# A change to a kernel

A Trainium2 kernel in Tile. Each change is traced through the code before it is run; then its result is given, and at the end why.

## The inputs

From the reference program:

~~~python
D_MODEL = 1024
BATCH = 1
SEQ = 256
DEPTH = 1
GRID_W = 64
CTX_LEN = 256
N_DIR = 2
CONV_K = 5
CHUNK = 64
EPS = 1e-6
FFN_RES = 0.5
D_FF = 2816
GDN_HEADS = 8
GDN_DK = 128
GDN_DV = 128
GDN_QK = GDN_HEADS * GDN_DK
GDN_V = GDN_HEADS * GDN_DV
MB_INNER = 2 * D_MODEL
MB_HEADDIM = 64
MB_HEADS = MB_INNER // MB_HEADDIM
MB_GROUPS = 2
MB_HPG = MB_HEADS // MB_GROUPS
MB_STATE = 128
MB_XBC = MB_INNER + 2 * MB_GROUPS * MB_STATE
IN_SIZES = (2 * GDN_QK + GDN_V, GDN_V, N_DIR * GDN_HEADS, N_DIR * GDN_HEADS, MB_INNER, MB_XBC, N_DIR * MB_HEADS, 2 * D_MODEL)
D_IN = 2 * GDN_QK + 2 * GDN_V + 2 * N_DIR * GDN_HEADS + MB_INNER + MB_XBC + N_DIR * MB_HEADS + 2 * D_MODEL
kernel_name = "hybrid_gdn_ssd_macaron_prefix"
_first_inputs = setup_inputs
_narrow_inputs = setup_inputs
~~~

The reference program's inputs, by name, type and shape:

~~~text
x: float32 [1, 256, 1024]
c: float32 [1, 1024]
ctx: float32 [1, 256, 1024]
c_ctx: float32 [1024]
w_ada: float32 [1, 1024, 9216]
b_ada: float32 [1, 9216]
norm_g: float32 [1, 3, 1024]
ffn_w_gu: float32 [1, 2, 1024, 5632]
ffn_w_down: float32 [1, 2, 2816, 1024]
w_in: float32 [1, 1024, 10848]
gdn_conv_w: float32 [1, 5, 3072]
gdn_A_log: float32 [1, 2, 8]
gdn_dt_bias: float32 [1, 2, 8]
gdn_norm_g: float32 [1, 128]
mb_conv_w: float32 [1, 5, 2560]
mb_conv_b: float32 [1, 2560]
mb_A_log: float32 [1, 2, 32]
mb_dt_bias: float32 [1, 2, 32]
mb_D: float32 [1, 32]
mb_norm_g: float32 [1, 2048]
w_branch_gdn: float32 [1, 1024, 1024]
w_branch_mb: float32 [1, 2048, 1024]
w_out: float32 [1, 1024, 1024]
final_g: float32 [1024]
~~~

## The kernel

This version passes the check below. Parts that the changes do not touch are left out, as marked.

~~~python
from contextlib import ExitStack
import concourse.bass as bass
import concourse.tile as tile
from concourse import mybir
F32 = mybir.dt.float32
F32R = mybir.dt.float32r
AF = mybir.ActivationFunctionType
ALU = mybir.AluOpType
AX = mybir.AxisListType
PSUM = bass.MemoryType.PSUM
DRAM = bass.MemoryType.DRAM
P = 128
D = 1024
KD = 8
NL = 256
NT = 512
FF = 2816
MF = 22
EPS = 1e-6
TF = (2, 3, 0, 1)
TB = (3, 2, 1, 0)
S4 = 16
BANKS = dict(mm=2, tr=1, ch=2, sd=1, mg=2)
NRAW, NHI, NLO = 3, 3, 3
TAGS = dict(tA=4, tS=3, tL=2, tM=2, tZ=2)
T4 = 2
NCV = 2
POOLC = lambda t, s: s == 1
ZLO = ("pool",)
PLAN = """9/block_decay 10/k9 5/elim 13/dts 19/g5 20/v2 g10 v7 13/chain_start m0 s0 m1 s1 m2 m3 22/q9 B_part x17 lat_h C_part
    30/zB5 zA9 g17 chain_out 13/s2 s3 15/ssd_pre h40 50/y0 51/gdn_out 52/y1 70/mb_out"""
NG = 5
GQ = 0
SSE = "gvg"
EST = ("t4", "tt")
XDT = "c4"
YOT = "tS"
XWT = "tA"
SSX = "vvvv"
SSY = "vv"
ZK = ()
ZV = 9
L2T = ('ch', 'tr')
GRT = ('c4', 'tt')
BG = (3, 0, 3)
WLO = ("dve", "dve")
TC_KW = dict(schedule_with_timeline_sim=True)
CHUNKS = ((8, 8, 4, 2), (6, 6, 6, 4))
PASSES = (((0, 8), (8, 8), (16, 4), (20, 2)), ((0, 6), (6, 6), (12, 6), (18, 4)))
SQE = "gvgv"
NF = 3
KLO = ("pool", "pool")
KSP = 4
NQ = 0
KCV = ("tt", 4)
PGT = ("sd",)
L2B = ("tr",)
KL = ("pool",)
GL = ("dve",)
MDE = "gv"
ADA_PE = [(0, 0), (1, 0), (2, 0)]
ADA_G = [(1, 1), (3, 0), (4, 1), (5, 0), (6, 1), (7, 0)]
def body(tc, I, out, dbg=None):
    nc = tc.nc
    with ExitStack() as ctx:
        Kernel(tc, ctx, I, out, dbg).run()
class Ks:
    def __init__(self, kern, nk, n, name, dt=F32R, lazy=False, tag="s4"):
        w = min(nk, 1024 // n)
        self.new = lambda: (kern.s4 if tag == "s4" else kern.tt)([P, w, n], name, dt)
        self.t = [None if lazy else self.new() for _ in range(-(-nk // w))]
        self.w = w
    def __getitem__(self, k):
        if self.t[k // self.w] is None:
            self.t[k // self.w] = self.new()
        return self.t[k // self.w][:, k % self.w]
class Packed:
    def __init__(self, t):
        self.t = t
    def __getitem__(self, k):
        j = k // 2
        return self.t[j // 2 * 2][:, k % 2, NL * (j % 2):NL * (j % 2) + NL]
class Ring:
    def __init__(self, kern, nslots, name, tag="s4"):
        if tag == "s4":
            t = [kern.s4([P, 2, 512], f"{name}{i}") for i in range(nslots)]
        else:
            t = [kern.tp.tile([P, 2, 512], F32, tag=tag, bufs=nslots, name=f"{name}{i}") for i in range(nslots)]
        self.b = [x[:, j] for x in t for j in range(2)]
        self.i = 0
    def __call__(self, shape=None):
        a = self.b[self.i % len(self.b)]
        self.i += 1
        if shape is None:
            return a
        if len(shape) == 2:
            return a[:, 0:shape[1]]
        return a[:, 0:shape[1] * shape[2]].rearrange("p (a b) -> p a b", a=shape[1])
class Kernel:
    def __init__(self, tc, ctx, I, out, dbg):
        self.tc, self.nc, self.I, self.out = tc, tc.nc, I, out
        self.dbg = dbg or (lambda name, ap: None)
        pool = lambda name, bufs=1, **kw: ctx.enter_context(tc.tile_pool(name=name, bufs=bufs, **kw))
# ... lines 104 to 113 left out
    def const(self, shape, name, dt=F32):
        return self.cp.tile(shape, dt, name=name)
    def load_const(self, name, shape, bcast=False):
        t = self.const(shape, name)
        src = self.I[name]
        self.nc.scalar.dma_start(t, src.to_broadcast(shape) if bcast else src)
        return t
    def s4(self, shape, name, dt=F32):
        return self.sp.tile(shape, dt, tag="s4", bufs=S4, name=name)
    def prio(self, p):
        self.tc.cur_priority = 1000000 * p
    def t4(self, shape, name, dt=F32, bufs=3):
        return self.tp.tile(shape, dt, tag="t4", bufs=T4, name=name)
    def t2(self, shape, name, dt=F32, tag="tA"):
        return self.tp.tile(shape, dt, tag=tag, bufs=TAGS[tag], name=name)
    def mmp(self, shape=(P, 512), name="acc"):
        return self.pm.tile(list(shape), F32, tag="mm", bufs=BANKS["mm"], name=name)
    def mm4(self, i, shape=(P, 512), name="acc"):
        return self.mmp(shape, name) if i % 4 < 2 else self.smp(shape, name, "mg")
    def smp(self, shape=(P, 512), name="psx", tag="tr"):
        return self.ps.tile(list(shape), F32, tag=tag, bufs=BANKS[tag], name=name)
    def unit(self, src, eng="dve", ahead=True, slots=None):
        nc = self.nc
        n = src.shape[-1]
        keep, self.tc.cur_priority = self.tc.cur_priority, self.wprio if ahead else self.tc.cur_priority
        raw = self.raw([P, n], "raw")
        (nc.gpsimd if eng == "pool" and GQ else nc.sync).dma_start(raw, src)
        if slots:
            hi, lo = slots([P, n], "whk", F32R), slots([P, n], "wlk", F32R)
        else:
            hi = self.wp.tile([P, n], F32R, tag="whi", bufs=NHI, name="whi")
            lo = self.wp.tile([P, n], F32R, tag="wlo", bufs=NLO, name="wlo")
        nc.scalar.copy(hi, raw)
        eng = nc.gpsimd if eng == "pool" else nc.vector
        eng.tensor_tensor(lo, raw, hi.bitcast(F32), op=ALU.subtract)
        if ahead:
# ... lines 150 to 152 left out
    def raw(self, shape, name):
        return self.wp.tile(shape, F32, tag="raw", bufs=NRAW, name=name)
    def mm3(self, acc, wh, wl, xh, xl, start, stop):
        mm = self.nc.tensor.matmul
        mm(acc, wh, xh, start=start, stop=False)
        mm(acc, wh, xl, start=False, stop=False)
        mm(acc, wl, xh, start=False, stop=stop)
    def run(self):
        self.prio(1)
        self.setup()
        h = self.norm_h(0, NT, self.ada_first())
        self.ffn(0, h, NT, self.ada_rest())
        self.mixer(self.norm_h(1, NT))
        self.ffn(1, self.norm_h(2, NL), NL, None)
        self.final()
    def setup(self):
        nc, I = self.nc, self.I
# ... lines 170 to 193 left out
        def tri(name, op, sign):
            t = self.const([P, P], name)
            nc.gpsimd.affine_select(out=t, in_=ones, pattern=[[-sign, P]], base=0, channel_multiplier=sign,
                                    compare_op=op, fill=0.0)
            return t
        self.ident = tri("ident", ALU.is_equal, 1)
# ... lines 200 to 202 left out
    def ada_col(self, w, s, out, pool=False):
        if pool:
            pr = self.t4([P, D], "adap")
            self.nc.gpsimd.tensor_tensor(pr, w, self.cs[s], op=ALU.mult)
            self.nc.scalar.activation(pr, pr, AF.Copy, accum_out=out)
            return
        self.nc.vector.tensor_tensor_reduce(
            out=self.junk, in0=w, in1=self.cs[s], scale=1.0, scalar=0.0,
            op0=ALU.mult, op1=ALU.add, accum_out=out)
    def ada_first(self):
        nc, V = self.nc, self.nc.vector
# ... lines 214 to 217 left out
        def load():
            k = len(loads)
            if k < KD:
                loads.append(Ks(self, 2, D, "wada", F32))
                for c in range(2):
                    nc.sync.dma_start(loads[k][c], self.I["wada01"][k, c])
# ... lines 224 to 249 left out
        def gen():
            for t in range(16, 72):
                w = self.raw([P, D], "wadat")
                nc.sync.dma_start(w, self.I["wadaT"][t - 16])
                for s in range(2 if t < 40 else 1):
                    self.ada_col(w, s, self.ada[s][:, t:t + 1], POOLC(t, s))
                if t in (23, 39, 47, 71):
                    lo = {23: 16, 39: 24, 47: 40, 71: 48}[t]
                    for s in range(2 if t < 40 else 1):
                        a = self.ada[s][:, lo:t + 1]
                        nc.vector.tensor_tensor(a, a, self.b_ada[:, lo:t + 1], op=ALU.add)
                yield
        return gen()
    def rsqrt(self, out, in_, scale, eps):
        self.nc.vector.tensor_scalar(out=out, in0=in_, scalar1=scale, scalar2=eps, op0=ALU.mult, op1=ALU.add)
        mh = self.mhalf
        if len(out.shape) == 3:
            mh = mh.rearrange("p (a o) -> p a o", o=1)
        self.nc.gpsimd.tensor_tensor(out, out, mh.to_broadcast(list(out.shape)), op=ALU.pow)
# ... lines 269 to 304 left out
        pr = self.smp([P, nt * P], "psr", tag)
# ... lines 306 to 308 left out
    def mod_cols(self, i, n):
        ns = n // NL
        sc = self.const([P, KD, ns], f"sc{i}")
        sh = self.const([P, KD, ns], f"sh{i}")
        for s in range(ns):
            a = self.ada[s]
            self.nc.vector.scalar_tensor_tensor(out=sc[:, :, s], in0=a[:, 24 * i + 8:24 * i + 16], scalar=1.0,
                                                in1=self.norm_g[:, i], op0=ALU.add, op1=ALU.mult)
            self.nc.vector.tensor_copy(sh[:, :, s], a[:, 24 * i:24 * i + 8])
        for k in range(KD):
            yield sc[:, k], sh[:, k]
# ... lines 320 to 343 left out
    def all_h(self, gen):
        for hH, hL, k, cols in gen:
            pass
        return hH, hL
    def ffn(self, i, hg_, n, bg):
        nc, I = self.nc, self.I
# ... lines 350 to 366 left out
        for ch in CHUNKS[i]:
# ... lines 368 to 397 left out
            for k0, nk in ((k0, nk) for k0, nk in PASSES[i] if m0 <= k0 < m0 + ch):
                units = {}
                for grp in ([(1,), (0,)] if nk == 2 else [tuple(range(len(streams)))]):
                    g0, g1 = NL * grp[0], NL * grp[-1] + NL
                    for t in range(8 * nk):
# ... lines 403 to 409 left out
                        if k == 0:
                            acc = self.mm4(self.na, [P, g1 - g0])
                            self.na += 1
                        sl = slice((t % 8) * P, (t % 8) * P + P)
                        a = k0 - m0 + k
                        self.mm3(acc, wh[:, sl], wl[:, sl], aH[a][:, g0:g1], aL[a][:, g0:g1], k == 0, k == nk - 1)
# ... lines 416 to 424 left out
    def final(self):
        nc = self.nc
        fg = self.load_const("final_g", [P, KD])
        r = self.rstd_rows((0,), "rstdf")
        for k in range(KD):
            nc.scalar.activation(self.x[0][k], self.x[0][k], AF.Copy, scale=fg[:, k:k + 1])
        for j in range(4):
            y = self.t2([P, 2, NL], "y")
            nc.vector.tensor_tensor(y, self.x[0].t[j // 2][:, 2 * (j % 2):2 * (j % 2) + 2],
                                    r.rearrange("p (o n) -> p o n", o=1).to_broadcast([P, 2, NL]), op=ALU.mult)
            (nc.sync, nc.scalar)[j % 2].dma_start(self.out[:, 2 * j:2 * j + 2], y)
    def proj(self, name, u, hH, hL, n, lo="pool"):
        wh, wl = self.unit(self.I[name][u], lo)
        acc = self.mmp([P, n])
        for k in range(KD):
            sl = slice(k * P, k * P + P)
            self.mm3(acc, wh[:, sl], wl[:, sl], hH[k][:, 0:n], hL[k][:, 0:n], k == 0, k == KD - 1)
        return acc
    def conv_silu(self, acc, n, cw, outt=None, bias=None, cv=None):
        nc = self.nc
        R = n // 64
# ... lines 446 to 464 left out
    def mixer(self, hg):
        nc, I = self.nc, self.I
        wu = [self.abd_unit()] + [self.unit(I["wk"][h], KLO[h], slots=(self.c4, self.t4)[h]) for h in range(2)]
        accs = [self.mmp([96, NT]), self.mmp(), self.smp(name="acc", tag="mg")]
        late = []
        for hH, hL, k, cols in hg:
            for i, ((wh, wl), a) in enumerate(zip(wu, accs)):
                w = a.shape[0]
                sl = slice(k * w, k * w + w)
                arg = (a[:, cols], wh[:, sl], wl[:, sl], hH[k][:, cols], hL[k][:, cols], k == 0, k == KD - 1)
                if cols.start == 0 and k >= KSP:
# ... lines 476 to 481 left out
        self.xsd = self.dp.tile([P, KD, NL], F32, name="xsd")
# ... lines 483 to 490 left out
        G = dict(k=k, g=g, zB=zB, zA=zA, v=self.values(), x=self.xs_gen(), q=self.q_gen(), h=self.ssd_all())
        T = {}
# ... lines 493 to 507 left out
            else:
                getattr(self, a)()
        for q in G.values():
            assert next(q, 0) == 0
        self.prio(80)
    def mix_setup(self):
        nc, V = self.nc, self.nc.vector
        self.ncb = self.ne = 0
        self.cbuf = [self.const([P, 8, 68], f"cbuf{i}") for i in range(2)]
        for b in self.cbuf:
            nc.gpsimd.memset(b, 0.0)
        self.cwg = self.load_const("cwg", [P, 24, 5])
        self.cwm = self.load_const("cwm", [P, 20, 5])
        self.cbias = self.load_const("cbm", [P, 20])
        for t in (self.cwg, self.cwm, self.cbias):
            V.tensor_scalar(out=t, in0=t, scalar1=0.5, scalar2=None, op0=ALU.mult)
        self.mbd = self.load_const("mbD", [P, 32], True)
        self.mbg = self.load_const("mbg", [P, 16])
        self.sgn = self.load_const("sgn", [P, 1])
        self.gng = self.load_const("gng", [P, 1])
        V.tensor_scalar(out=self.gng, in0=self.gng, scalar1=0.5, scalar2=None, op0=ALU.mult)
        dt = lambda shape, name: self.dp.tile(shape, F32, name=name)
        self.gsd = dt([64, P], "gsd")
        self.asd = dt([P, P], "asd")
        self.ksc = dt([4, P, 8, P], "ksc")
        self.kTsc = dt([4, P, 8, P], "kTsc")
        self.vsc = dt([4, P, 8, P], "vsc")
        self.xsc = dt([4, P, 2048], "xsc")
        self.gsc = dt([16, P, NL], "gsc")
        self.zAsc = dt([8, P, NL], "zAsc")
        self.zsc = dt([2, 4, P, 512], "zsc")
        self.Gsd = dt([8, 4, P, P], "Gsd")
        self.Tsd = dt([P, 2, 32, 32], "Tsd")
    def abd_unit(self):
        nc = self.nc
        keep, self.tc.cur_priority = self.tc.cur_priority, self.wprio
        raw = self.raw([P, KD * 96], "rawabd")
        nc.sync.dma_start(raw, self.I["wabd"])
        wh = self.wp.tile([P, KD * 96], F32R, tag="whi", bufs=NHI, name="whabd")
        nc.scalar.copy(wh, raw)
        wl = self.wp.tile([P, KD * 96], F32R, tag="wlo", bufs=NLO, name="wlabd")
        nc.gpsimd.tensor_tensor(wl, raw, wh.bitcast(F32), op=ALU.subtract)
        self.wprio = self.tc.cur_priority
        self.tc.cur_priority = keep
        return wh, wl
    def softplus(self, sp, e, z2, x):
        nc, V = self.nc, self.nc.vector
        V.tensor_scalar(out=e, in0=x, scalar1=-1.0, scalar2=None, op0=ALU.mult)
        V.tensor_tensor(e, e, x, op=ALU.min)
        nc.scalar.activation(e, e, AF.Exp)
        V.tensor_scalar(out=sp, in0=e, scalar1=2.0, scalar2=None, op0=ALU.add)
        V.reciprocal(sp, sp)
        V.tensor_tensor(e, e, sp, op=ALU.mult)
        V.tensor_tensor(z2, e, e, op=ALU.mult)
        V.tensor_scalar(out=sp, in0=z2, scalar1=1.0 / 17, scalar2=None, op0=ALU.mult)
        for q in (15, 13, 11, 9, 7, 5, 3):
            V.scalar_tensor_tensor(out=sp, in0=sp, scalar=1.0 / q, in1=z2, op0=ALU.add, op1=ALU.mult)
        V.scalar_tensor_tensor(out=sp, in0=sp, scalar=1.0, in1=e, op0=ALU.add, op1=ALU.mult)
        V.tensor_scalar(out=x, in0=x, scalar1=0.0, scalar2=None, op0=ALU.max)
        V.scalar_tensor_tensor(out=sp, in0=sp, scalar=2.0, in1=x, op0=ALU.mult, op1=ALU.add)
    def abdt(self, acc):
        nc, V, I = self.nc, self.nc.vector, self.I
        C = self.const
        mm = nc.tensor.matmul
        ct = self.t2([96, NT], "abdc", tag="tM")
        nc.scalar.copy(ct, acc)
        pab = self.smp([P, 4, 96], "pab", "sd")
        for t in range(4):
            nc.tensor.transpose(pab[:, t], ct[:, t * P:t * P + P], self.ident[0:96, 0:96])
        ab = self.t2([P, 96], "abias", tag="tS")
        nc.scalar.dma_start(ab, I["abias"].to_broadcast([P, 96]))
        alog = self.alog = C([P, 80], "alogs")
        al = self.t2([P, 80], "alog", tag="tS")
        nc.scalar.dma_start(al, I["alog"].to_broadcast([P, 80]))
        ab3 = ab.rearrange("p (o c) -> p o c", o=1)
        xab = self.t2([P, 4, 32], "xab", tag="tS")
        V.tensor_tensor(xab, pab[:, :, 0:32], ab3[:, :, 0:32].to_broadcast([P, 4, 32]), op=ALU.add)
        xdt = self.xdt = C([P, 4, 64], "dt")
        V.tensor_tensor(xdt, pab[:, :, 32:96], ab3[:, :, 32:96].to_broadcast([P, 4, 64]), op=ALU.add)
        nc.scalar.activation(alog, al, AF.Exp)
        V.tensor_scalar(out=alog, in0=alog, scalar1=-1.0, scalar2=None, op0=ALU.mult)
        gb = self.t2([P, 4, 64], "gb", tag="tL")
        gc = gb[:, 0].rearrange("p (t u) -> p t u", t=4)
        nbt = self.nbt = C([P, 4, 16], "nbt")
        bt = self.bt = C([P, 4, 16], "bt")
        nc.scalar.activation(bt, xab[:, :, 16:32], AF.Exp, scale=-1.0)
        sp = self.t2([P, 4, 16], "spa", tag="tM")
        self.softplus(sp, C([P, 4, 16], "spe"), C([P, 4, 16], "spz"), xab[:, :, 0:16])
        g = C([P, 4, 16], "g16")
        V.tensor_tensor(g, sp, alog[:, 0:16].rearrange("p (o c) -> p o c", o=1).to_broadcast([P, 4, 16]), op=ALU.mult)
        V.tensor_scalar(out=bt, in0=bt, scalar1=1.0, scalar2=None, op0=ALU.add)
        V.reciprocal(bt, bt)
        V.tensor_scalar(out=nbt, in0=bt, scalar1=-1.0, scalar2=None, op0=ALU.mult)
        for i in (2, 3):
            V.tensor_copy(gb[:, i].rearrange("p (t u) -> p t u", t=4), nbt)
        pc = self.smp([P, 2, 4, 16], "pcs", "mg")
        for d, tri in enumerate((self.UT, self.LT)):
            mm(pc[:, 0, :, 8 * d:8 * d + 8], tri, g[:, :, 8 * d:8 * d + 8], start=True, stop=True)
        mm(pc[:, 1], self.ones, g, start=True, stop=True)
        V.tensor_copy(gc, pc[:, 0])
        V.tensor_copy(gb[:, 1], gb[:, 0])
        pr = self.smp([P, 2, P], "prow", "mg")
        for i in range(2):
            nc.tensor.transpose(pr[:, i], gb[:, 2 * i:2 * i + 2].rearrange("p a b -> p (a b)"), self.ident)
        rows = self.t2([64, P], "rows", tag="tL")
        nc.scalar.copy(rows, pr[0:64, 0])
        nc.scalar.dma_start(self.gsd, rows)
        self.gn, self.nb = C([P, 64], "gn"), C([P, 64], "nb")
        for hb in range(2):
            hs = slice(hb * 64, hb * 64 + 64)
            V.tensor_scalar(out=self.gn[hs], in0=pr[hs, 0, hs], scalar1=self.sgn[hs], scalar2=None, op0=ALU.mult)
            V.tensor_copy(self.nb[hs], pr[hs, 1, hs])
        self.gcA = C([P, 4, 16], "gcA")
        V.tensor_copy(self.gcA, gc)
        gc = self.gcA
        ngc = self.ngc = C([P, 4, 16], "ngc")
        V.tensor_scalar(out=ngc, in0=gc, scalar1=-1.0, scalar2=None, op0=ALU.mult)
        neg = self.neg = C([P, 4, 16], "neg")
        nc.scalar.activation(neg, gc, AF.Exp)
        V.tensor_scalar(out=neg, in0=neg, scalar1=-1.0, scalar2=None, op0=ALU.mult)
        wk = self.wk = C([P, 4, 16], "wk")
        V.tensor_tensor(wk, pc[:, 1], gc, op=ALU.subtract)
        nc.scalar.activation(wk, wk, AF.Exp)
        V.tensor_tensor(wk[:, :, 8:16], wk[:, :, 8:16], bt[:, :, 8:16], op=ALU.mult)
        egt = self.egt = C([P, 4, 16], "egt")
        nc.scalar.activation(egt, pc[:, 1], AF.Exp)
    def dts(self):
        nc, V = self.nc, self.nc.vector
        C = self.const
        mm = nc.tensor.matmul
        x = self.t2([P, 4, 64], "dtx", tag="tZ")
        e = self.t2([P, 4, 64], "dte", tag="tZ")
        z2 = self.t2([P, 4, 64], "dtz", tag="tL")
        V.tensor_copy(x, self.xdt)
        dt = self.dt = self.xdt
        self.softplus(dt, e, z2, x)
        g = self.t2([P, 4, 64], "dtg", tag="tL")
        V.tensor_tensor(g, dt, self.alog[:, 16:80].rearrange("p (o c) -> p o c", o=1).to_broadcast([P, 4, 64]), op=ALU.mult)
        pc = self.smp([P, 2, 4, 64], "pcd", "mg")
        for d, tri in enumerate((self.UT, self.LT)):
            mm(pc[:, 0, :, 32 * d:32 * d + 32], tri, g[:, :, 32 * d:32 * d + 32], start=True, stop=True)
        mm(pc[:, 1], self.ones, g, start=True, stop=True)
        gc = self.gc = C([P, 4, 64], "gc")
        V.tensor_copy(gc, pc[:, 0])
        gt = self.gt = C([P, 4, 64], "gt")
        V.tensor_copy(gt, pc[:, 1])
        pr = self.smp([P, P], "prow", "mg")
        nc.tensor.transpose(pr, gc[:, 0:2].rearrange("p t c -> p (t c)"), self.ident)
        rw = self.t2([P, P], "rows_a", tag="tL")
        nc.scalar.copy(rw, pr)
        nc.scalar.dma_start(self.asd, rw)
    def l2(self, src, n, dst, scale, eps, tags=("tr", "tr"), buf=None):
        nc, V = self.nc, self.nc.vector
        nt = n // P
        pv = self.smp([P, nt, P], "l2t", tags[0])
        for t in range(nt):
            nc.tensor.transpose(pv[:, t], src[:, t * P:t * P + P], self.ident)
        sq = buf([P, nt, P]) if buf else self.t2([P, nt, P], "l2q")
        nc.scalar.activation(sq, pv, AF.Square)
        r = self.tp.tile([P, nt], F32, tag="l2r", bufs=2, name="l2r")
        V.tensor_reduce(out=r, in_=sq, op=ALU.add, axis=AX.X)
        self.rsqrt(r, r, scale, eps)
        tok = self.t2([P, nt, P], "l2n")
        V.tensor_tensor(tok, pv, r.rearrange("p (t o) -> p t o", o=1).to_broadcast([P, nt, P]), op=ALU.mult)
        pb = self.smp([P, n], "l2b", tags[1])
        for t in range(nt):
            nc.tensor.transpose(pb[:, t * P:t * P + P], tok[:, t], self.ident)
        nc.scalar.copy(dst, pb)
        return tok
    def keys(self, accs):
        nc = self.nc
        N = self.N = self.n8([P, 2, 32, 32], "N")
        cv = Ring(self, KCV[1], "kcv", KCV[0])
        kb = Ring(self, 3, "kb", "ring")
        for h in range(8):
            acc = accs[h] if h < len(accs) else self.proj("wk", h, self.hH, self.hL, NT, KL[h % len(KL)])
            s = self.conv_silu(acc, NT, self.cwg[:, 8 + h], cv=cv)
            kT = self.t2([P, NT], "kT", tag="tS")
            tok = self.l2(s, NT, kT, 1.0, EPS, ("ch", L2B[h % len(L2B)]), kb)
            nc.scalar.dma_start(self.kTsc[:, :, h].rearrange("t p c -> p t c"), kT.rearrange("p (t c) -> p t c", t=4))
            nc.scalar.dma_start(self.ksc[:, :, h].rearrange("t p c -> p t c"), tok)
            pg = self.smp([P, 4, P], "pg", PGT[h % len(PGT)])
            for t in range(4):
                ts = slice(t * P, t * P + P)
                nc.tensor.matmul(pg[:, t], kT[:, ts], kT[:, ts], start=True, stop=True)
            G = kb([P, 4, P])
            nc.scalar.copy(G, pg)
            nc.sync.dma_start(self.Gsd[h].rearrange("t r c -> r t c"), G)
            for hb in range(2):
                for sb in range(2):
                    hs = slice(hb * 64 + sb * 32, hb * 64 + sb * 32 + 32)
                    for d in range(2):
                        r = hb * 64 + 8 * d + h
                        (nc.sync, nc.scalar)[NQ * d].dma_start(N[r:hb * 64 + 64:16, sb], self.Gsd[h, :, hs, hs])
            yield
    def block_decay(self):
        nc, G = self.nc, self.nc.gpsimd
        gn, nb = self.gn, self.nb
        self.D = []
        for sb in range(2):
            D = self.c4([P, 32, 32], "D")
            row, col = self.bc(gn[:, 32 * sb:32 * sb + 32], 32, 32), self.rep(gn[:, 32 * sb:32 * sb + 32], 32)
            G.tensor_tensor(D, row, col, op=ALU.subtract)
            G.affine_select(out=D, in_=D, pattern=[[1, 32], [-1, 32]], base=0, channel_multiplier=0,
                            compare_op=ALU.is_gt, fill=-1e30)
            nc.scalar.activation(D, D, AF.Exp)
            G.tensor_tensor(D, D, self.bc(nb[:, 32 * sb:32 * sb + 32], 32, 32), op=ALU.mult)
            self.D.append(D)
    def decay(self, t, d):
        nc = self.nc
        gr = self.c4([P, 8, P], "gr")
        src = self.gsd[16 * t + 8 * d:16 * t + 8 * d + 8].rearrange("(o h) p -> o h p", o=1)
        nc.sync.dma_start(gr, src.to_broadcast([P, 8, P]))
        E = self.c4([P, 8, P], "E")
        s = -1 if d == 0 else 1
        nc.gpsimd.affine_select(out=E, in_=gr, pattern=[[0, 8], [-s, P]], base=0, channel_multiplier=s,
                                compare_op=ALU.is_ge, fill=-1e30)
        for h in range(8):
# ... lines 726 to 728 left out
    def tt(self, shape, name, dt=F32):
        return self.tp.tile(shape, dt, tag="tt", bufs=4, name=name)
    def kt(self, shape, name):
        return self.tp.tile(shape, F32, tag="kt", bufs=2, name=name)
    def c4(self, shape, name, dt=F32):
        return self.tp.tile(shape, dt, tag="c4", bufs=2, name=name)
    @staticmethod
    def bc(ap, n, w):
        return ap.rearrange("p (h o) -> p h o", o=1).to_broadcast([ap.shape[0], n, w])
    @staticmethod
    def rep(ap, n):
        return ap.rearrange("p (o c) -> p o c", o=1).to_broadcast([ap.shape[0], n, ap.shape[1]])
    def n8(self, shape, name):
        return self.sp.tile(shape, F32, tag="n8", bufs=1, name=name)
    def elim(self):
        nc, V, N = self.nc, self.nc.vector, self.N
        for sb in range(2):
            V.tensor_tensor(N[:, sb], N[:, sb], self.D[sb], op=ALU.mult)
        for k in range(1, 31):
            nr = 31 - k
# ... lines 749 to 752 left out
            V.tensor_tensor(o, o, tmp, op=ALU.add)
        for sb in range(2):
            V.memset(N[:, sb].rearrange("p r c -> p (r c)")[:, 0:1024:33], 1.0)
        nc.sync.dma_start(self.Tsd, N)
    def tok_major(self, s, dst, name):
        nc = self.nc
        pv = self.smp([P, 4, P], "ptm")
        for t in range(4):
            nc.tensor.transpose(pv[:, t], s[:, t * P:t * P + P], self.ident)
        xt = self.t2([P, 4, P], name)
        nc.scalar.copy(xt, pv)
        nc.scalar.dma_start(dst, xt)
    def values(self):
        for h in range(8):
            acc = self.proj("wv", h, self.hH, self.hL, NT)
            s = self.conv_silu(acc, NT, self.cwg[:, 16 + h])
            self.tok_major(s, self.vsc[:, :, h].rearrange("t p c -> p t c"), "vt")
            yield
    def lat_h(self):
        nc = self.nc
        for i, X in enumerate((self.hH, self.hL)):
            for j in (0, 2):
                dst, src = X.t[j][:, :, NL:NT], X.t[j + 1].bitcast(F32)[:, :, 0:NL]
                if i:
                    nc.vector.tensor_copy(dst, src)
                else:
                    nc.scalar.copy(dst, src)
        self.hH, self.hL = Packed(self.hH.t), Packed(self.hL.t)
    def q_gen(self):
        qT = self.qT = Ks(self, 8, NL, "qT", F32)
        for h in range(8):
            acc = self.proj("wq", h, self.hH, self.hL, NL)
            s = self.conv_silu(acc, NL, self.cwg[:, h])
            self.l2(s, NL, qT[h], 128.0, 128.0 * EPS)
            yield
    def xs_gen(self):
        for m in range(16):
            acc = self.proj("wxs", m, self.hH, self.hL, NT)
            s = self.conv_silu(acc, NT, self.cwm[:, m], None, self.cbias[:, m:m + 1])
            self.tok_major(s, self.xsc[:, :, m * P:m * P + P].rearrange("t p c -> p t c"), "xst")
            yield
    def B_part(self):
        nc = self.nc
        BT = self.BT = self.s4([P, 2, NT], "BT")
        BC = self.s4([P, 1024], "BC")
        self.CT = BC[:, 0:512].rearrange("p (g n) -> p g n", g=2)
        Btok = self.Btok = BC[:, 512:1024].rearrange("p (t g n) -> p t g n", t=2, g=2)
        for gi in range(2):
# ... lines 801 to 803 left out
            for t in range(2):
                nc.tensor.transpose(pv[:, t], BT[:, gi, NL + t * P:NL + t * P + P], self.ident)
            nc.scalar.copy(Btok[:, :, gi], pv)
    def C_part(self):
        for gi in range(2):
            acc = self.proj("wBC", 2 + gi, self.hH, self.hL, NL)
            self.conv_silu(acc, NL, self.cwm[:, 18 + gi], self.CT[:, gi], self.cbias[:, 18 + gi:19 + gi])
    def zB_gen(self):
        nc, V = self.nc, self.nc.vector
        for cb in range(4):
            accs = [self.mmp([P, 512]) for _ in range(2)]
            for kk in range(4):
                wh, wl = self.unit(self.I["wzB"][4 * cb + kk], ZLO[kk % len(ZLO)])
                for j in range(2):
                    k = 2 * kk + j
                    wsl = slice(512 * j, 512 * j + 512)
                    for t in range(2):
                        sl = slice(t * P, t * P + P)
                        mm = nc.tensor.matmul
                        mm(accs[t], self.hH[k][:, sl], wh[:, wsl], start=k == 0, stop=False)
                        mm(accs[t], self.hH[k][:, sl], wl[:, wsl], start=False, stop=False)
                        mm(accs[t], self.hL[k][:, sl], wh[:, wsl], start=False, stop=k == 7)
            for t in range(2):
                th = self.t2([P, 512], "zbt", tag="tZ")
# ... lines 828 to 831 left out
    def zA_gen(self):
        nc, V = self.nc, self.nc.vector
        for m in range(8):
            acc = self.proj("wzA", m, self.hH, self.hL, NL, ZLO[m % len(ZLO)])
            th = self.t2([P, NL], "zth", tag="tZ")
            nc.scalar.activation(th, acc, AF.Tanh, scale=0.5)
            V.scalar_tensor_tensor(out=th, in0=th, scalar=1.0, in1=acc, op0=ALU.add, op1=ALU.mult)
            nc.scalar.dma_start(self.zAsc[m], th)
            yield
    def g_gen(self):
        for m in range(16):
            acc = self.proj("wg", m, self.hH, self.hL, NL, GL[m % len(GL)])
            th = self.t2([P, NL], "gth", tag="tZ")
            self.nc.scalar.activation(th, acc, AF.Tanh, scale=0.5)
            self.nc.scalar.dma_start(self.gsc[m], th)
            yield
    def merge(self, s):
        nc, V = self.nc, self.nc.vector
        tiles = (TF[s], TB[s])
        bt, nbt, bc = self.bt, self.nbt, self.bc
        lo, hi = slice(0, 64), slice(64, 128)
        idl, idh = self.ident[lo, lo], self.ident[hi, hi]
        TT = [self.tt([P, 8, P], f"TT{d}") for d in range(2)]
        TD = self.t2([P, 8, 64], "TD", tag="tM")
        V.memset(TT[0][hi, :, lo], 0.0)
        V.memset(TT[1][lo, :, hi], 0.0)
        for r in (0, 64):
            V.memset(TT[1][r:r + 32, :, r + 32:r + 64], 0.0)
            V.memset(TD[r:r + 32, :, 32:64], 0.0)
        Lm = self.tp.tile([P, 16, 96], F32, tag="lm", bufs=1, name="Lm")
        L21, L10 = Lm[:, :, 0:64], Lm[:, :, 64:96]
        RA, RB = self.t4([P, 16, 64], "RA"), self.t2([P, 16, 32], "RB", tag="tL")
        q4 = [slice(32 * i, 32 * i + 32) for i in range(4)]
        c2 = [slice(0, 32), slice(32, 64)]
        part = lambda d, q: TD[q4[q], :, c2[q % 2]] if d == 0 else TT[1][q4[q], :, q4[q]]
        for d in range(2):
            t = tiles[d]
            nc.sync.dma_start(L21[hi, 8 * d:8 * d + 8], self.Gsd[:, t, 64:128, 0:64].rearrange("h r c -> r h c"))
            g = self.gsd[16 * t + 8 * d:16 * t + 8 * d + 8].rearrange("(o h) p -> o h p", o=1)
            nc.sync.dma_start(RA[hi, 8 * d:8 * d + 8], g[:, :, 0:64].to_broadcast([64, 8, 64]))
            src = self.Tsd.rearrange("(b j h) s r c -> b j s r h c", b=2, h=8)
            for q in range(4):
                nc.sync.dma_start(part(d, q), src[q // 2, 2 * t + d, q % 2])
            for hb in range(2):
                r0 = 64 * hb
                nc.sync.dma_start(L10[q4[2 * hb + 1], 8 * d:8 * d + 8],
                                  self.Gsd[:, t, r0 + 32:r0 + 64, r0:r0 + 32].rearrange("h r c -> r h c"))
                nc.sync.dma_start(RB[r0:r0 + 64, 8 * d:8 * d + 8], g[:, :, r0:r0 + 32].to_broadcast([64, 8, 32]))
        MS, MM = (V if c == "v" else nc.gpsimd for c in MDE)
        for d in range(2):
            ds = slice(8 * d, 8 * d + 8)
            for rows, A in ((hi, RA), (slice(0, P), RB)):
                a, b = A[rows, ds], bc(self.gcA[rows, tiles[d], ds], 8, A.shape[2])
                MS.tensor_tensor(a, *((b, a) if d == 0 else (a, b)), op=ALU.subtract)
        for rows, A, L in ((q4[1], RB, L10), (q4[3], RB, L10), (hi, RA, L21)):
            nc.scalar.activation(A[rows], A[rows], AF.Exp)
            MM.tensor_tensor(L[rows], L[rows], A[rows], op=ALU.mult)
        px = self.smp([P, 2, 8, 32], "pTx", "mg")
        pw = self.smp([P, 2, 8, 32], "pTw", "mg")
        B1 = self.t2([P, 2, 8, 32], "TB1", tag="tM")
        mm = nc.tensor.matmul
        for q in (1, 3):
            for d in range(2):
                for h in range(8):
                    mm(px[q4[q], d, h], part(d, q)[:, h], self.ident[q4[q], q4[q]], start=True, stop=True)
        for q in (1, 3):
            for d in range(2):
                V.tensor_tensor(B1[q4[q], d], px[q4[q], d], bc(nbt[q4[q], tiles[d], 8 * d:8 * d + 8], 8, 32), op=ALU.mult)
        for q in (0, 2):
            for d in range(2):
                for h in range(8):
                    mm(pw[q4[q], d, h], L10[q4[q + 1], 8 * d + h], B1[q4[q + 1], d, h], start=True, stop=True)
        for q in (0, 2):
            nc.scalar.copy(B1[q4[q]], pw[q4[q]])
        for q in (0, 2):
            for d in range(2):
                for h in range(8):
                    mm(px[q4[q + 1], d, h], B1[q4[q], d, h], part(d, q)[:, h], start=True, stop=True)
        for q in (0, 2):
            nc.scalar.copy(TD[q4[q + 1], :, c2[0]], px[q4[q + 1], 0])
            V.tensor_copy(TT[1][q4[q + 1], :, q4[q]], px[q4[q + 1], 1])
        t0, t1 = tiles
        pf, pb = (self.smp([P, 8, 64], f"pTa{d}", "mg") for d in range(2))
        for h in range(8):
            mm(pf[lo, h], TD[lo, h], idl, start=True, stop=True)
            mm(pf[hi, h], TD[hi, h], idh, start=True, stop=True)
        for h in range(8):
            mm(pb[hi, h], TT[1][hi, h, hi], idh, start=True, stop=True)
        Z = Lm[:, :, 0:64].rearrange("p (d h) c -> p d h c", d=2)
        Wt = B1.rearrange("p d h c -> p (d h c)").rearrange("p (h c) -> p h c", c=64)[hi]
        V.tensor_tensor(TT[0][hi, :, hi], pf[hi], bc(bt[hi, t0, 0:8], 8, 64), op=ALU.mult)
        V.tensor_tensor(Wt, pb[hi], bc(bt[hi, t1, 8:16], 8, 64), op=ALU.mult)
        V.tensor_tensor(TT[0][lo, :, lo], pf[lo], bc(bt[lo, t0, 0:8], 8, 64), op=ALU.mult)
        pf, pb = (self.smp([P, 8, 64], f"pTz{d}", "mg") for d in range(2))
        for h in range(8):
            mm(pf[lo, h], L21[hi, h], TT[0][hi, h, hi], start=True, stop=True)
        for h in range(8):
            mm(pb[lo, h], L21[hi, 8 + h], Wt[:, h], start=True, stop=True)
        nc.scalar.copy(Z[lo, 0], pf[lo])
        nc.scalar.copy(Z[lo, 1], pb[lo])
        pf, pb = (self.smp([P, 8, 64], f"pTu{d}", "mg") for d in range(2))
        for h in range(8):
            mm(pf[lo, h], TD[lo, h], Z[lo, 0, h], start=True, stop=True)
        for h in range(8):
            mm(pb[hi, h], Z[lo, 1, h], TT[1][lo, h, lo], start=True, stop=True)
        V.tensor_tensor(TT[0][lo, :, hi], pf[lo], bc(nbt[lo, t0, 0:8], 8, 64), op=ALU.mult)
        nc.scalar.activation(TT[1][hi, :, lo], pb[hi], AF.Copy, scale=-1.0)
        return TT
    def chain_start(self):
        self.ch = Ring(self, 3, "ch", "ring")
        self.S = self.n8([P, 16, P], "S")
    def chain_out(self):
        self.o = [self.s4([P, 8, P], f"o{t}") for t in range(2)]
        for t in range(2):
            self.nc.gpsimd.memset(self.o[t], 0.0)
    def chain_step(self, s, TT):
        nc, V = self.nc, self.nc.vector
        ch, S, bc = self.ch, self.S, self.bc
        lat = s >= 2
        for d in range(2):
            t = (TF[s], TB[s])[d]
            ts = slice(t * P, t * P + P)
            if s > 0:
                kT = self.kt([P, 8, P], "kTt")
                nc.sync.dma_start(kT, self.kTsc[t])
            if lat:
                QK, Qi = self.decay(t, d)
                for q in range(2):
                    hq = slice(4 * q, 4 * q + 4)
                    pq = self.smp([P, 4, P], "pq", "ch")
                    for j in range(4):
# ... lines 963 to 966 left out
                for j in range(2):
                    hs = slice(4 * j, 4 * j + 4)
                    nc.gpsimd.tensor_tensor(Qi[:, hs], Qi[:, hs], self.qT.t[j][:, :, ts], op=ALU.mult)
            hqs = [slice(4 * q, 4 * q + 4) for q in range(2)]
            vt = [ch([P, 4, P]) for _ in range(2)]
            for q in range(2):
                nc.sync.dma_start(vt[q], self.vsc[t, :, hqs[q]])
            if s < 3:
                kt = [ch([P, 4, P]) for _ in range(2)]
                for q in range(2):
                    nc.sync.dma_start(kt[q], self.ksc[t, :, hqs[q]])
            if s > 0:
                pp = [self.smp([P, 4, P], "pP", "ch") for _ in range(2)]
# ... lines 980 to 987 left out
            for q in range(2):
                us = slice(8 * d + 4 * q, 8 * d + 4 * q + 4)
                pn = self.smp([P, 4, P], "pn", "ch")
                for j in range(4):
# ... lines 992 to 1025 left out
        nc, V = self.nc, self.nc.vector
# ... lines 1027 to 1049 left out
        mg = self.mg = Ks(self, 8, NL, "mg", F32)
# ... lines 1051 to 1055 left out
    def ssd_pre(self):
        nc, V = self.nc, self.nc.vector
        gt, gc, dt = self.gt, self.gc, self.dt
# ... lines 1059 to 1087 left out
        BT, CT = self.BT, self.CT
# ... lines 1089 to 1098 left out
    def ssd_off(self, gi, hf):
        nc, V, G = self.nc, self.nc.vector, self.nc.gpsimd
# ... lines 1101 to 1103 left out
        EW, ED, EO = (V if c == "v" else G for c in SSE)
# ... lines 1105 to 1139 left out
    def ssd_diag(self, gi, hf, i):
        nc, V, G = self.nc, self.nc.vector, self.nc.gpsimd
# ... lines 1142 to 1144 left out
        EW, ED, EO = (V if c == "v" else G for c in SSE)
        h0 = 32 * d + 16 * gi + 8 * hf
# ... lines 1147 to 1156 left out
        E = getattr(self, EST[self.ne % len(EST)])([P, 8, P], "Es")
# ... lines 1158 to 1164 left out
        py = self.smp([P, 8, 64], "pyd", ("sd", "tr")[t])
# ... lines 1166 to 1168 left out
    def ssd_gate(self, gi, hf):
        nc, V = self.nc, self.nc.vector
        y, xl = self.yx[gi, hf]
        for t in range(2):
            zt = self.t2([P, 512], "zt", tag="tL")
            nc.sync.dma_start(zt, self.zsc[t, 2 * gi + hf])
            V.tensor_tensor(y[:, t], y[:, t], zt, op=ALU.mult)
            nc.scalar.activation(zt, y[:, t], AF.Square, accum_out=self.rsum[:, t, gi, hf:hf + 1])
    def ssd_norm(self, gi):
        V = self.nc.vector
        r = self.const([P, 2], f"yr{gi}")
        V.tensor_tensor(r, self.rsum[:, :, gi, 0], self.rsum[:, :, gi, 1], op=ALU.add)
        self.rsqrt(r, r, 1.0 / 1024, 4 * EPS)
        for hf in range(2):
            y = self.yx[gi, hf][0]
            for t in range(2):
                V.tensor_scalar(out=y[:, t], in0=y[:, t], scalar1=r[:, t:t + 1], scalar2=None, op0=ALU.mult)
    def ssd_all(self):
# ... lines 1187 to 1191 left out
        yield
        for n, q in enumerate(qs):
            for i in range(4):
                self.ssd_diag(*q, i)
# ... lines 1196 to 1203 left out
    def ssd_out(self, gi):
        nc, V = self.nc, self.nc.vector
# ... lines 1206 to 1208 left out
        for c2 in range(4):
            pv = self.smp([P, 2, NL], "pyb", "tr")
            for j in range(2):
                c = 2 * c2 + j
                for t in range(2):
                    nc.tensor.transpose(pv[:, j, t * P:t * P + P], y[c // 4][:, t, (c % 4) * P:(c % 4) * P + P], self.ident)
            for j in range(2):
                c = 2 * c2 + j
# ... lines 1217 to 1220 left out
    def mb_out(self):
        nc, V, I = self.nc, self.nc.vector, self.I
        mg = self.mg
        mH = Ks(self, 8, NL, "mH")
        mL = Ks(self, 8, NL, "mL")
        for m in range(8):
            acc = self.mmp([P, NL])
            for u in range(2):
                wh, wl = self.unit(I["wbm"][2 * m + u])
                yH, yL = self.yb[u]
                for k in range(8):
                    sl = slice(k * P, k * P + P)
                    self.mm3(acc, wh[:, sl], wl[:, sl], yH[k], yL[k], u == 0 and k == 0, u == 1 and k == 7)
            gb = self.t2([P, NL], "gb", tag="tL")
            nc.sync.dma_start(gb, self.gsc[8 + m])
            V.scalar_tensor_tensor(out=gb, in0=gb, scalar=1.0, in1=acc, op0=ALU.add, op1=ALU.mult)
            V.tensor_tensor(gb, gb, mg[m], op=ALU.add)
            nc.scalar.copy(mH[m], gb)
            V.tensor_tensor(mL[m], gb, mH[m].bitcast(F32), op=ALU.subtract)
        self.x[0] = Ks(self, KD, NL, "xl", F32)
        gm = self.const([P, 8], "gmix")
        V.tensor_scalar(out=gm, in0=self.ada[0][:, 40:48], scalar1=0.5, scalar2=None, op0=ALU.mult)
        for m in range(8):
            acc = self.proj("wo", m, mH, mL, NL, "dve")
            xs = self.x[0][m]
            xo = self.t2([P, NL], "xo", tag="tL")
            nc.sync.dma_start(xo, self.xsd[:, m])
            V.scalar_tensor_tensor(out=xs, in0=acc, scalar=gm[:, m:m + 1], in1=xo, op0=ALU.mult, op1=ALU.add)
def _tiles(w, pairs):
    import numpy as np
    K, M = w.shape
    t = w.reshape(K // 128, 128, M // 128, 128)
    n = len(pairs) // 8
    o = np.empty((n, 128, 8, 128), w.dtype)
    for i, (m, k) in enumerate(pairs):
        o[i // 8, :, i % 8] = t[k, :, m]
    return o.reshape(n, 128, 1024)
def layout(inp):
    import numpy as np
    A = {}
    c = np.ascontiguousarray
    A["xl"] = c(inp["x"][0].T.reshape(8, 128, 256).transpose(1, 0, 2))
    A["xc"] = c(inp["ctx"][0].T.reshape(8, 128, 256).transpose(1, 0, 2))
    cc = np.stack([inp["c"][0], inp["c_ctx"]], 0)
    A["cT"] = c(cc.reshape(2, 8, 128).transpose(2, 1, 0))
    A["crow"] = c(cc[None])
    wa = inp["w_ada"][0]
    w1 = np.empty((8, 2, 128, 1024), wa.dtype)
    for k in range(8):
        for cc in range(2):
            blk = wa[:, 1024 * cc + 128 * k:1024 * cc + 128 * k + 128]
            w1[k, cc] = blk.reshape(8, 128, 128).transpose(1, 0, 2).reshape(128, 1024) if (k, cc) in ADA_PE else blk.T
    A["wada01"] = w1
    A["wadaT"] = c(wa[:, 2048:].T.reshape(56, 128, 1024))
    A["b_ada"] = c(inp["b_ada"][0].reshape(72, 128).T)
    A["norm_g"] = c(inp["norm_g"][0].reshape(3, 8, 128).transpose(2, 0, 1))
    A["final_g"] = c(inp["final_g"].reshape(8, 128).T)
    full = lambda M, K: [(m, k) for m in range(M // 128) for k in range(K // 128)]
    for i in range(2):
        gu = inp["ffn_w_gu"][0, i]
        A[f"wgu{i}"] = _tiles(gu, [(m + 22 * g, k) for m in range(22) for g in range(2) for k in range(8)])
        A[f"wdn{i}"] = _tiles(inp["ffn_w_down"][0, i], [(m, k0 + k) for k0, nk in PASSES[i] for m in range(8) for k in range(nk)])
    for i, nm in enumerate((3, NF)):
        gu = inp["ffn_w_gu"][0, i].reshape(8, 128, 44, 128)
        if nm:
            A[f"wgs{i}"] = c(np.stack([gu[:, :, m + 22 * g] for m in range(nm) for g in range(2)], 2).reshape(8, 128, 256 * nm))
    w = inp["w_in"][0]
    cut = np.cumsum([0, 1024, 1024, 1024, 1024, 16, 16, 2048, 2048, 256, 256, 64, 2048])
    q, k, v, za, a, b, zb, xs, B, C, dt, gt = [w[:, cut[i]:cut[i + 1]] for i in range(12)]
    A["wk"], A["wv"], A["wq"], A["wzA"] = (_tiles(t, full(1024, 1024)) for t in (k, v, q, za))
    A["wg"] = _tiles(gt, full(2048, 1024))
    A["wxs"] = _tiles(xs, full(2048, 1024))
    A["wBC"] = _tiles(np.concatenate([B, C], 1), full(512, 1024))
    A["wzB"] = c(zb.reshape(4, 2, 128, 4, 512).transpose(3, 0, 2, 1, 4).reshape(16, 128, 1024))
    A["wabd"] = c(np.concatenate([a, b, dt], 1).reshape(8, 128, 96).transpose(1, 0, 2).reshape(128, 768))
    z = np.zeros(16, np.float32)
    A["abias"] = c(np.concatenate([inp["gdn_dt_bias"].reshape(16), z, inp["mb_dt_bias"].reshape(64)])[None])
    A["alog"] = c(np.concatenate([inp["gdn_A_log"].reshape(16), inp["mb_A_log"].reshape(64)])[None])
    A["sgn"] = np.where(np.arange(128) // 8 % 2 == 0, 1, -1).astype(np.float32).reshape(128, 1)
    A["mbD"] = c(inp["mb_D"].reshape(1, 32))
    A["mbg"] = c(inp["mb_norm_g"].reshape(16, 128).T)
    A["gng"] = c(inp["gdn_norm_g"].reshape(128, 1))
    A["cwg"] = c(inp["gdn_conv_w"][0].reshape(5, 24, 128).transpose(2, 1, 0))
    A["cwm"] = c(inp["mb_conv_w"][0].reshape(5, 20, 128).transpose(2, 1, 0))
    A["cbm"] = c(inp["mb_conv_b"].reshape(20, 128).T)
    A["wbg"] = _tiles(inp["w_branch_gdn"][0], full(1024, 1024))
    A["wbm"] = _tiles(inp["w_branch_mb"][0], full(1024, 2048))
    A["wo"] = _tiles(inp["w_out"][0], full(1024, 1024))
    return A
def kernel(**inputs):
    import numpy as np
    import concourse.bacc as bacc
    from concourse.bass_utils import run_bass_kernel_spmd as run
    nc = bacc.Bacc("TRN2", target_bir_lowering=False, num_devices=1)
    arrays = layout(inputs)
    I = {n: nc.dram_tensor("in_" + n, a.shape, mybir.dt.from_np(a.dtype), kind="ExternalInput").ap()
         for n, a in arrays.items()}
    out = nc.dram_tensor("out_0", (128, 8, 256), F32, kind="ExternalOutput").ap()
# ... lines 1319 to 1321 left out
    y = r.results[0]["out_0"]
    return np.ascontiguousarray(y.transpose(2, 1, 0).reshape(1, 256, 1024))
~~~

## The check

Each version is built for the chip and then run in the instruction-level simulator with its race detector on. The run must end, and the outputs must be finite and agree with the reference within bounds. A version can fail by a data race, a semaphore race, a deadlock, NaN or inf, wrong values, a read of memory that it has not written, or a refusal by the build. The simulator fills memory that was never written with NaN and refuses most reads of bytes that still belong to an earlier tile. Tile gives a tile its slot at its first write; tiles of one tag take their slots in the order in which the code first writes them, while other ready work may be reordered; a deadlock over slots is found when the kernel is built.

## Change 1, to the kernel above

~~~diff
--- before.py
+++ after.py
@@ -51,7 +51,7 @@
 NF = 3
 KLO = ("pool", "pool")
 KSP = 4
-NQ = 0
+NB = (3, 5, 7)
 KCV = ("tt", 4)
 PGT = ("sd",)
 L2B = ("tr",)
@@ -523,7 +523,6 @@
             V.tensor_scalar(out=t, in0=t, scalar1=0.5, scalar2=None, op0=ALU.mult)
         self.mbd = self.load_const("mbD", [P, 32], True)
         self.mbg = self.load_const("mbg", [P, 16])
-        self.sgn = self.load_const("sgn", [P, 1])
         self.gng = self.load_const("gng", [P, 1])
         V.tensor_scalar(out=self.gng, in0=self.gng, scalar1=0.5, scalar2=None, op0=ALU.mult)
         dt = lambda shape, name: self.dp.tile(shape, F32, name=name)
@@ -536,7 +535,7 @@
         self.gsc = dt([16, P, NL], "gsc")
         self.zAsc = dt([8, P, NL], "zAsc")
         self.zsc = dt([2, 4, P, 512], "zsc")
-        self.Gsd = dt([8, 4, P, P], "Gsd")
+        self.Gsd = dt([8, 4, P + 1, P], "Gsd")
         self.Tsd = dt([P, 2, 32, 32], "Tsd")
     def abd_unit(self):
         nc = self.nc
@@ -586,8 +585,12 @@
         V.tensor_tensor(xdt, pab[:, :, 32:96], ab3[:, :, 32:96].to_broadcast([P, 4, 64]), op=ALU.add)
         nc.scalar.activation(alog, al, AF.Exp)
         V.tensor_scalar(out=alog, in0=alog, scalar1=-1.0, scalar2=None, op0=ALU.mult)
-        gb = self.t2([P, 4, 64], "gb", tag="tL")
-        gc = gb[:, 0].rearrange("p (t u) -> p t u", t=4)
+        gb = self.t2([P, 64], "gb", tag="tM")
+        sel = [self.t2([P, 16, 4, 2], f"sel{i}", tag="tL") for i in range(2)]
+        for q in sel:
+            nc.gpsimd.memset(q, 0.0)
+        halves = slice(0, 64), slice(64, P)
+        gc = gb.rearrange("p (t u) -> p t u", t=4)
         nbt = self.nbt = C([P, 4, 16], "nbt")
         bt = self.bt = C([P, 4, 16], "bt")
         nc.scalar.activation(bt, xab[:, :, 16:32], AF.Exp, scale=-1.0)
@@ -598,25 +601,28 @@
         V.tensor_scalar(out=bt, in0=bt, scalar1=1.0, scalar2=None, op0=ALU.add)
         V.reciprocal(bt, bt)
         V.tensor_scalar(out=nbt, in0=bt, scalar1=-1.0, scalar2=None, op0=ALU.mult)
-        for i in (2, 3):
-            V.tensor_copy(gb[:, i].rearrange("p (t u) -> p t u", t=4), nbt)
+        for hb, hs in enumerate(halves):
+            V.tensor_copy(sel[1][hs, :, :, hb], nbt[hs].rearrange("p t u -> p u t"))
         pc = self.smp([P, 2, 4, 16], "pcs", "mg")
         for d, tri in enumerate((self.UT, self.LT)):
             mm(pc[:, 0, :, 8 * d:8 * d + 8], tri, g[:, :, 8 * d:8 * d + 8], start=True, stop=True)
         mm(pc[:, 1], self.ones, g, start=True, stop=True)
         V.tensor_copy(gc, pc[:, 0])
-        V.tensor_copy(gb[:, 1], gb[:, 0])
-        pr = self.smp([P, 2, P], "prow", "mg")
-        for i in range(2):
-            nc.tensor.transpose(pr[:, i], gb[:, 2 * i:2 * i + 2].rearrange("p a b -> p (a b)"), self.ident)
-        rows = self.t2([64, P], "rows", tag="tL")
+        for hb, hs in enumerate(halves):
+            V.tensor_copy(sel[0][hs, :, :, hb], pc[hs, 0].rearrange("p t u -> p u t"))
+        pr = self.smp([P, 3, P], "prow", "mg")
+        nc.tensor.transpose(pr[0:64, 0], gb, self.ident)
+        for i, q in enumerate(sel):
+            q = q.rearrange("p u t b -> p (u t b)")
+            for hb, hs in enumerate(halves):
+                mm(pr[:, 1 + i, 0:64], q[hs], self.ident[hs, hs], start=hb == 0, stop=hb == 1)
+        rows = self.t2([64, P], "rows", tag="tM")
         nc.scalar.copy(rows, pr[0:64, 0])
         nc.scalar.dma_start(self.gsd, rows)
         self.gn, self.nb = C([P, 64], "gn"), C([P, 64], "nb")
-        for hb in range(2):
-            hs = slice(hb * 64, hb * 64 + 64)
-            V.tensor_scalar(out=self.gn[hs], in0=pr[hs, 0, hs], scalar1=self.sgn[hs], scalar2=None, op0=ALU.mult)
-            V.tensor_copy(self.nb[hs], pr[hs, 1, hs])
+        V.tensor_copy(self.gn[0:64], pr[0:64, 1, 0:64])
+        V.tensor_scalar(out=self.gn[64:P], in0=pr[64:P, 1, 0:64], scalar1=-1.0, scalar2=None, op0=ALU.mult)
+        V.tensor_copy(self.nb, pr[:, 2, 0:64])
         self.gcA = C([P, 4, 16], "gcA")
         V.tensor_copy(self.gcA, gc)
         gc = self.gcA
@@ -692,13 +698,13 @@
                 nc.tensor.matmul(pg[:, t], kT[:, ts], kT[:, ts], start=True, stop=True)
             G = kb([P, 4, P])
             nc.scalar.copy(G, pg)
-            nc.sync.dma_start(self.Gsd[h].rearrange("t r c -> r t c"), G)
-            for hb in range(2):
-                for sb in range(2):
-                    hs = slice(hb * 64 + sb * 32, hb * 64 + sb * 32 + 32)
-                    for d in range(2):
-                        r = hb * 64 + 8 * d + h
-                        (nc.sync, nc.scalar)[NQ * d].dma_start(N[r:hb * 64 + 64:16, sb], self.Gsd[h, :, hs, hs])
+            nc.sync.dma_start(self.Gsd[h, :, 0:P].rearrange("t r c -> r t c"), G)
+            if h in NB:
+                h0 = max([0] + [q + 1 for q in NB if q < h])
+                src = self.Gsd[h0:h + 1].rearrange("h t r c -> (h t r c)").rearrange("(p s x) -> p s x", s=2, x=32 * (P + 1))
+                src = src[:, :, 0:32 * P].rearrange("p s (r c) -> p s r c", c=P)[:, :, :, 0:32]
+                for d in range(2):
+                    nc.sync.dma_start(N[64 * d + 8 * h0:64 * d + 8 * h + 8], src)
             yield
     def block_decay(self):
         nc, G = self.nc, self.nc.gpsimd
@@ -869,9 +875,9 @@
             nc.sync.dma_start(L21[hi, 8 * d:8 * d + 8], self.Gsd[:, t, 64:128, 0:64].rearrange("h r c -> r h c"))
             g = self.gsd[16 * t + 8 * d:16 * t + 8 * d + 8].rearrange("(o h) p -> o h p", o=1)
             nc.sync.dma_start(RA[hi, 8 * d:8 * d + 8], g[:, :, 0:64].to_broadcast([64, 8, 64]))
-            src = self.Tsd.rearrange("(b j h) s r c -> b j s r h c", b=2, h=8)
+            src = self.Tsd.rearrange("(d h t b) s r c -> d t b s r h c", d=2, t=4, b=2)
             for q in range(4):
-                nc.sync.dma_start(part(d, q), src[q // 2, 2 * t + d, q % 2])
+                nc.sync.dma_start(part(d, q), src[d, t, q // 2, q % 2])
             for hb in range(2):
                 r0 = 64 * hb
                 nc.sync.dma_start(L10[q4[2 * hb + 1], 8 * d:8 * d + 8],
@@ -1296,7 +1302,6 @@
     z = np.zeros(16, np.float32)
     A["abias"] = c(np.concatenate([inp["gdn_dt_bias"].reshape(16), z, inp["mb_dt_bias"].reshape(64)])[None])
     A["alog"] = c(np.concatenate([inp["gdn_A_log"].reshape(16), inp["mb_A_log"].reshape(64)])[None])
-    A["sgn"] = np.where(np.arange(128) // 8 % 2 == 0, 1, -1).astype(np.float32).reshape(128, 1)
     A["mbD"] = c(inp["mb_D"].reshape(1, 32))
     A["mbg"] = c(inp["mb_norm_g"].reshape(16, 128).T)
     A["gng"] = c(inp["gdn_norm_g"].reshape(128, 1))
~~~

### Trace

1. The diff, hunk by hunk.
- `NQ` goes; `NB = (3, 5, 7)` arrives.
- The `sgn` constant and its input array go.
- `Gsd` becomes `[8, 4, P + 1, P]`.
- In `abdt`, `gb` becomes `[P, 64]` in tM. Two `sel` tiles `[P, 16, 4, 2]` enter tL. `rows` moves to tM.
- `pr` becomes `[P, 3, P]` in tag mg. It takes one transpose and four K=64 matmuls. `gn` and `nb` are read from it.
- In `keys`, `N` is loaded in batches after h = 3, 5, 7 through a skewed view of `Gsd`.
- In `merge`, the `Tsd` view becomes `(d h t b)`.

2. Names. The printed uses of `NQ` and `self.sgn` are both removed. `mixer`, `elim` and others are partly left out, so a hidden use cannot be judged. `NB` is defined at module level before `keys` reads it.

3. Skewed view. One (h, t) block holds 129*128 = 16512 elements. With x = 32*129 = 4128 and s = 2, one p step is 8256 = 64*128 + 64, which is row 64, column 64. One s step is row 32, column 32. So p = (h, t, hb), and each s selects a diagonal 32x32 block. The last one starts at 12384; row 31, column 31 is at 12384 + 3968 + 31 = 16383, the last element of row 127. Is the unwritten pad row read? The slice `0:32 * P` reaches 16480, but `[:, :, :, 0:32]` cuts it back to 16383. The pad stays outside the read.

4. Batches. At h = 3, h0 = 0: the source has 4*4*2 = 32 p and the destination is 64d+0 to 64d+32. At h = 5, h0 = 4: 16 p to 64d+32..48. At h = 7, h0 = 6: 16 p to 64d+48..64. All 128 partitions are filled before `elim`. The source blocks were written by the `self.Gsd[h, :, 0:P]` DMAs earlier in the code, and Tile orders that DRAM dependency.

5. DMA shape. The source is [8256, 32][4128, 2][128, 32][1, 32], against partitions with 2048 contiguous elements. The destination takes partitions from dim 0 only, as required. Runs are 128 B; 32*64 = 2048 of them over 16 engines is 128 each, far below 65,535. Four dimensions are more than the printed older DMAs use; whether the builder restricts that is not shown, so this remains a residual build risk.

6. Partition order. `sel` flattens to u*8 + t*2 + b, and u = 8d + h gives 64d + 8h + 2t + b. This equals the destination order of step 4. `Tsd` is split as (d h t b), and `src[d, t, q // 2, q % 2]` is [r, h, c] = [32, 8, 32], the shape of `part(d, q)`. The sign is + for partitions 0-63 (d = 0) and - for 64-127, matching the old `sgn` by direction.

7. Values in `sel`. The gpsimd memset zeroes each tile, then rows 0-63 fill b = 0 and rows 64-127 fill b = 1. Both copies have shape [64, 16, 4] on each side. For column (u, t, b), `q[hs]` against `ident[hs, hs]` gives token 64*hb + j, and zero where b differs from hb. The sum over hb is the wanted value. `gb` still transposes to row 16t + u for `gsd`, so its readers get the same rows.

8. Slots. tM first writes run `ct`, `sp`, `gb`, `rows`. `gb` needs `ct` released, whose readers are the four `pab` transposes. `rows` needs `sp` released, last read in making `g`. Both precede in code, giving no cycle. tL holds `sel` 0 and 1 until their matmuls, with no third tL tile in `abdt`. In mg, `pc` and `pr` use two slots as before. `pr` is 3*128*4 = 1536 B, inside one bank.

9. Accumulation bits. The transpose finishes its own columns first. For i = 0, `start=hb == 0` clears the bank's bits and overwrites columns 128-191; hb = 1 adds there. For i = 1 the clear comes after group 0 is issued, and its data stays. In issue order the sums are right. Slot 0 partitions 64-127 are unwritten, and only `pr[0:64, 0]` is read.

10. Row tiles of those four matmuls. hb = 0 takes its operands from partitions 0-63, and hb = 1 from 64-127. Both write `pr[:, 1 + i, 0:64]`, all four quadrants of one bank, 64 fp32 columns each. These are different row tiles of one tiling, neighbours on TensorE. The Trainium skill's PSUM page says such writes into one bank x quadrant raise a collision at 4 or more fp32 columns, and that software must synchronise them. Does anything stand between them? There is no reader, copy or other engine's instruction between hb = 0 and hb = 1. Tile gives two TensorE instructions queue order only, and its bank safety excepts exactly different row tiles in one bank.

11. Does in-order completion close this? The tensor engine page of the Trainium skill has matmuls start and complete in program order, but with row tiles running concurrently about 4 ns apart. That orders the ends, not the overlapping write streams. The hb = 0 / hb = 1 pair and the step from i = 0, hb = 1 to i = 1, hb = 0 are all exposed.

12. Comparison with the printed `merge`. `px[q4[q]]` uses row tiles 32 and 96, but into quadrants 1 and 3. `pf[lo]` reads rows lo while `pf[hi]` reads rows hi. The later `px[q4[q + 1]]` writes from row tile q follow engine copies out of `px` and `pw`. Adjacent unsynchronised row tiles there land in separate quadrants. The new `pr` pair has no such separation.

13. Readers. `V.tensor_copy(self.gn[0:64], ...)`, the scaled copy and the `nb` copy have one PSUM input each and fp32 SBUF outputs; Tile orders them after the matmuls. That does not order the matmuls among themselves.

14. Weighing. Indexing, slots, initialisation and the batch reads all close. The conflict of step 10 comes first, in `abdt`, before the key batches are used. It is present in the code, though its report depends on whether the checker follows row-tile overlap. Second is the four-dimensional DMA, a possible refusal. The forecast is a PSUM bank conflict between the hb = 0 and hb = 1 matmuls into `pr`, with a pass remaining a serious possibility because the arithmetic is right.

Verdict before the run: it fails with a data race (chance of passing: 47 in 100).

### Result

The version failed with a data race.

~~~text
PsumBankConflict: PSUM bank conflict (core 0): PE WRITE(prow_3330) and the earlier PE WRITE(prow_3330) both use PSUM bank 2, partitions 0-31, and nothing orders them: the earlier instruction is PE instruction #1927 and engine PE is only synchronized with PE instructions through #1913. PSUM collision: two Tensor Engine matmuls from different row tiles (stationary operands at SBUF partitions 0 and 64, tiling mode 64x128) write the same PSUM bank quadrant (partitions 0-127 and 0-127) without ordering. The PE array runs different row tiles of one tiling mode concurrently; on trn2 this is NRT error 1004 (PSUM_COLLISION) at 4 or more fp32 columns per matmul and silently wrong sums at 1-2 columns.
Prior Instruction I-3332 :  PE Matmult wait:S[DVE_49]>=443 out=[dt.float32@prow_3330_set+128:[[384, 128], [1, 64]]] in=[dt.float32@ident_114_set:[[128, 64], [1, 64]], dt.float32@sel0_3288_set:[[128, 64], [1, 128]]] start_tensor_calc=True stop_tensor_calc=False tile_size=(64, 128) tile_position=(0, 0) 
Current Instruction I-3333 :  PE Matmult wait:S[DVE_49]>=444 out=[dt.float32@prow_3330_set+128:[[384, 128], [1, 64]]] in=[dt.float32@ident_114_set+8256:[[128, 64], [1, 64]], dt.float32@sel0_3288_set+8192:[[128, 64], [1, 128]]] start_tensor_calc=False stop_tensor_calc=True tile_size=(64, 128) tile_position=(64, 0) 
~~~

## Trying a fix

Step 10 found this fault: I-3332 and I-3333 are its hb = 0 and hb = 1 matmuls into `pr[:, 1 + i, 0:64]`, at tile positions (0, 0) and (64, 0). A repair needs one shared row tile: stationary `q` and moving `self.ident[:, hs]`, both over 128 partitions.

~~~diff
--- before.py
+++ after.py
@@ -616,5 +616,5 @@
             q = q.rearrange("p u t b -> p (u t b)")
             for hb, hs in enumerate(halves):
-                mm(pr[:, 1 + i, 0:64], q[hs], self.ident[hs, hs], start=hb == 0, stop=hb == 1)
+                mm(pr[:, 1 + i, 0:64], q, self.ident[:, hs], start=hb == 0, stop=hb == 1)
         rows = self.t2([64, P], "rows", tag="tM")
         nc.scalar.copy(rows, pr[0:64, 0])
~~~

Column j of `self.ident[:, hs]` picks row 64*hb + j of `q`, so each sum is unchanged, while all four matmuls contract over 128 partitions in one row tile and need only queue order. Both `sel` tiles are zeroed first, so no unwritten row enters. No tile or slot is added. The failing run got past the build; the remaining risk is a fault in the batched `N` loads or the regrouped `Tsd`, whose indices agree on recount. Chance of passing: 89 in 100.

The patched version passed the check.

The run confirms that the conflict is gone and that, with the batched `N` loads and the regrouped `Tsd`, the outputs agree with the reference; the patched version was not run on a chip. The patch cures the fault: one row tile remains, so queue order suffices. It keeps the rest of the change. The try says that a repair needs one shared row tile, which is too strict: a PSUM tile for each row tile, with the two halves added afterwards, would also keep the writes apart. The printed code shows no other place to mend.

## Why change 1 failed

The deciding rule stands in the message and in the Trainium skill's PSUM page: two row tiles may not write one bank x quadrant at once, and software must order them.

Before the change, each transpose into `pr` took all 128 partitions of `gb`, so there was a single row tile and queue order was enough.

The fault is one that a chip can meet: the page reports error 1004 from 4 fp32 columns up, and here there are 64.

The trace in hindsight. The forecast was right, by the right cause. Step 10 decided it; steps 11 and 12 closed the two excuses, in-order completion and the row tiles in `merge`.

Step 5 is false where it says "Four dimensions are more than the printed older DMAs use": `nc.sync.dma_start(self.Tsd, N)` is already written over four dimensions, [128, 2, 32, 32], though both its sides are contiguous. The patched version keeps the skewed loads, the second suspicion, and it builds and passes, which settles that doubt for the check.

Step 14's doubt whether the checker follows row tiles is settled by the message. The step 11 pair across i, row tile 64 then 0, is likely exposed too, but the message names only the pair within i = 0. The left-out lines named in step 2 hid nothing that broke the patched version.

To carry over. When a change makes TensorE instructions take their operands from different row tiles of one tiling mode, check whether any two of them write one PSUM bank and quadrant with nothing but queue order between them, whether or not they accumulate and whichever columns they write; issue order on TensorE does not keep such writes apart.
